# A change to a kernel

A Trainium2 kernel in Tile for eight cores. Each change is traced through the code before it is run; then its result is given, and at the end why.

## The inputs

From the reference program:

~~~python
D_MODEL = 1024
BATCH = 1
SEQ = 1024
DEPTH = 1
DEC_BATCH = 1
DEC_SEQ = 512
PAST_LEN = 128
MIX_WIDTH = D_MODEL
HEAD_DIM = 64
D_FOURIER = MIX_WIDTH // 2
D_LRU = MIX_WIDTH - D_FOURIER
N_FOURIER_HEADS = D_FOURIER // HEAD_DIM
N_LRU_HEADS = D_LRU // HEAD_DIM
D_IN = D_FOURIER + 2 * D_LRU
CONV_WIDTH = 4
CONV_PAD_LEFT = 2
CONV_PAD_RIGHT = CONV_WIDTH - 1 - CONV_PAD_LEFT
LRU_C = 8.0
D_FF = 4 * D_MODEL
N_MOD = 6
EPS = 1e-6
kernel_name = "hybrid_fnet_rglru_adaln_encoder"
_drawn_inputs = setup_float32
def setup_float32(seed: int = 0) -> dict:
    key = jax.random.key(0)
    ks = jax.random.split(key, 24)
    f32 = jnp.float32
    nrm = lambda k, shape, scale: (jax.random.normal(k, shape, f32) * scale).astype(f32)
    a0 = jax.random.uniform(ks[18], (DEPTH, 2, D_LRU), f32, 0.9, 0.999)
    return {
        "x_prompt": nrm(ks[0], (BATCH, SEQ, D_MODEL), 1.0),
        "x_sample": nrm(ks[1], (DEC_BATCH, DEC_SEQ, D_MODEL), 1.0),
        "c_prompt": nrm(ks[2], (BATCH, D_MODEL), 1.0),
        "c_sample": nrm(ks[3], (DEC_BATCH, D_MODEL), 1.0),
        "g_mix": 1.0 + nrm(ks[4], (DEPTH, D_MODEL), 0.02),
        "g_mlp": 1.0 + nrm(ks[5], (DEPTH, D_MODEL), 0.02),
        "w_mod": nrm(ks[6], (DEPTH, D_MODEL, N_MOD * D_MODEL), 0.5 * D_MODEL ** -0.5),
        "b_mod": nrm(ks[7], (DEPTH, N_MOD * D_MODEL), 0.02),
        "w_in": nrm(ks[8], (DEPTH, D_MODEL, D_IN), D_MODEL ** -0.5),
        "w_fourier": nrm(ks[9], (DEPTH, N_FOURIER_HEADS, HEAD_DIM, HEAD_DIM), HEAD_DIM ** -0.5),
        "conv_w": nrm(ks[10], (DEPTH, CONV_WIDTH, D_LRU), 0.5),
        "conv_b": nrm(ks[11], (DEPTH, D_LRU), 0.02),
        "w_rgate": nrm(ks[12], (DEPTH, 2, N_LRU_HEADS, HEAD_DIM, HEAD_DIM), HEAD_DIM ** -0.5),
        "b_rgate": nrm(ks[13], (DEPTH, 2, N_LRU_HEADS, HEAD_DIM), 0.02),
        "w_igate": nrm(ks[14], (DEPTH, 2, N_LRU_HEADS, HEAD_DIM, HEAD_DIM), HEAD_DIM ** -0.5),
        "b_igate": nrm(ks[15], (DEPTH, 2, N_LRU_HEADS, HEAD_DIM), 0.02),
        "lru_lambda": jnp.log(a0) - jnp.log1p(-a0),
        "w_out": nrm(ks[16], (DEPTH, MIX_WIDTH, D_MODEL), MIX_WIDTH ** -0.5),
        "w_ff1": nrm(ks[17], (DEPTH, D_MODEL, D_FF), D_MODEL ** -0.5),
        "w_ff2": nrm(ks[19], (DEPTH, D_FF, D_MODEL), D_FF ** -0.5),
        "g_final": 1.0 + nrm(ks[20], (D_MODEL,), 0.02),
    }
def setup_float32(seed=0):
    import zlib
    import numpy as np
    out = dict(_drawn_inputs(seed))
    spreads = {}
    factors = {'g_mix': 8.0,
     'g_mlp': 18.057,
     'conv_b': 3.863,
     'b_rgate': 23.038,
     'b_igate': 8.0,
     'g_final': 8.049}
    for name, (base, spread) in spreads.items():
        noise = np.random.default_rng([zlib.crc32(name.encode()), seed]).standard_normal(out[name].shape)
        drawn = base * np.exp(spread * noise) if base else spread * noise
        out[name] = __import__('jax').numpy.asarray(drawn.astype(out[name].dtype))
    for name, factor in factors.items():
        out[name] = (out[name] * factor).astype(out[name].dtype)
    return out
def setup_inputs():
    return {k: jnp.asarray(v).astype(jnp.bfloat16) for k, v in setup_float32(0).items()}
~~~

## The kernel

This version passes the check below.

~~~python
import numpy as np
import ml_dtypes
import concourse.bass as bass
from concourse import mybir
from concourse.masks import make_identity
ACT = mybir.ActivationFunctionType
ALU = mybir.AluOpType
BF = mybir.dt.bfloat16
F32 = mybir.dt.float32
EPS = 1e-6
AXES = ("core_a", "core_b", "hbm")
GROUPS = [list(range(8))]
RSQ = ACT.Sqrt
RT2 = float(np.sqrt(2.0))
def input_shard_spec():
    return {
        "x_prompt": (None, AXES, None),
        "x_sample": (None, AXES, None),
        "w_fourier": (None, AXES, None, None),
        "conv_w": (None, None, AXES),
        "conv_b": (None, AXES),
        "w_rgate": (None, None, AXES, None, None),
        "b_rgate": (None, None, AXES, None),
        "w_igate": (None, None, AXES, None, None),
        "b_igate": (None, None, AXES, None),
        "lru_lambda": (None, None, AXES),
    }
def _tables():
    s = np.arange(512)[:, None]
    f = np.concatenate([np.arange(0, 513, 2), np.arange(1, 512, 2)])[None, :]
    ang = 2 * np.pi * ((s * f) % 1024) / 1024
    c = (np.cos(ang) / 32).reshape(4, 128, 513).transpose(1, 0, 2).reshape(128, 2052)
    sn = (np.sin(ang) / 32).reshape(4, 128, 513).transpose(1, 0, 2).copy()
    sn[:, :, 256] = 0.0
    sn = sn.reshape(128, 2052)
    d = np.arange(64)
    a = 2 * np.pi * ((d[:, None] * d[None, :]) % 64) / 64
    c64 = np.concatenate([np.cos(a), np.cos(a), np.sin(a), np.sin(a)], axis=1) / 8
    b = ml_dtypes.bfloat16
    return c.astype(b), sn.astype(b), c64.astype(b), np.eye(128)[::-1].astype(b)
def kernel(tc, ins, outs):
    nc = tc.nc
    pid = nc.partition_id()
    V, S, G, T, SY = nc.vector, nc.scalar, nc.gpsimd, nc.tensor, nc.sync
    np_c, np_s, np_c64, np_j = _tables()
    d_c = nc.inline_tensor(np_c, name="dft_c")
    d_s = nc.inline_tensor(np_s, name="dft_s")
    d_c64 = nc.inline_tensor(np_c64, name="dft_c64")
    d_j = nc.inline_tensor(np_j, name="antiid")
    def after(i, j, sync=True):
        cls = mybir.DependencyClass.Sync if sync else mybir.DependencyClass.NoSync
        tc.add_manual_dep(i.ins, j.ins.name, mybir.DependencyInfo(cls, mybir.DependencyReason.DATA), reason="order")
    from contextlib import ExitStack
    with ExitStack() as es:
        cst = es.enter_context(tc.tile_pool(name="cst", bufs=1))
        big = es.enter_context(tc.tile_pool(name="big", bufs=1))
        def at(name, shape, dt, kb):
            return big.tile(list(shape), dt, name=name, tag=name, offset=int(kb * 1024))
        def ct(name, shape, dt):
            return cst.tile(list(shape), dt, name=name)
        wk = es.enter_context(tc.tile_pool(name="wk", bufs=2))
        psp = es.enter_context(tc.tile_pool(name="psp", bufs=1, space=bass.MemoryType.PSUM))
        NB = {"z": 2, "g": 4, "h": 2}
        def ps(tag="g", shape=(128, 512), dt=F32):
            return psp.tile(list(shape), dt, name="ps_" + tag, tag=tag, bufs=NB[tag])
        xin = [at("xin0", [128, 1024], BF, 44), at("xin1", [64, 1024], BF, 46)]
        cT = ct("cT", [128, 2, 8], BF)
        S.dma_start(out=cT[:, 0, :], in_=ins["c_prompt"][0].rearrange("(p t) -> p t", t=8))
        SY.dma_start(out=xin[1][:], in_=ins["x_sample"][0])
        SY.dma_start(out=xin[0][:], in_=ins["x_prompt"][0])
        SY.dma_start(out=cT[:, 1, :], in_=ins["c_sample"][0].rearrange("(p t) -> p t", t=8))
        wmod1 = at("wmod1", [128, 8, 256], BF, 32)
        wm = ins["w_mod"][0].rearrange("(p t) n -> p t n", t=8)
        S.dma_start(out=wmod1[:], in_=wm[:, :, bass.ds(pid * 256, 256)])
        bmod = ct("bmod", [1, 768], BF)
        SY.dma_start(out=bmod[:, 0:256], in_=ins["b_mod"][:, bass.ds(pid * 256, 256)])
        win = at("win", [128, 8, 192], BF, 104)
        for b in range(3):
            SY.dma_start(out=win[:, :, b * 64:(b + 1) * 64],
                         in_=ins["w_in"][0, :, bass.ds(pid * 64 + b * 512, 64)].rearrange("(t p) c -> p t c", p=128))
        sv = ct("sv", [8, 128], BF)
        gsrc = ct("gsrc", [24, 128], BF)
        c64 = ct("c64", [64, 256], BF)
        wf = ct("wf", [64, 64], BF)
        jj_ = ct("jj", [128, 128], BF)
        wgd = ct("wgd", [128, 2, 64], BF)
        SY.dma_start(out=gsrc[0:8, :], in_=ins["g_mix"][0].rearrange("(t p) -> t p", p=128))
        SY.dma_start(out=gsrc[8:16, :], in_=ins["g_mlp"][0].rearrange("(t p) -> t p", p=128))
        SY.dma_start(out=gsrc[16:24, :], in_=ins["g_final"].rearrange("(t p) -> t p", p=128))
        SY.dma_start(out=c64[:], in_=d_c64[:, :])
        SY.dma_start(out=wf[:], in_=ins["w_fourier"][0, 0])
        SY.dma_start(out=jj_[:], in_=d_j[:, :])
        SY.dma_start(out=bmod[:, 256:768], in_=ins["b_mod"][:, bass.ds(pid * 512 + 2048, 512)])
        V.memset(sv[:], 0.0)
        G.dma_start(out=sv[7:8, :], in_=ins["lru_lambda"].rearrange("o a d -> o (a d)"))
        G.dma_start(out=sv[0:4, 0:64], in_=ins["conv_w"][0])
        G.dma_start(out=sv[4:5, 0:64], in_=ins["conv_b"][:, :])
        G.dma_start(out=sv[5:6, :], in_=ins["b_rgate"][:, :, 0, :].rearrange("o a d -> o (a d)"))
        G.dma_start(out=sv[6:7, :], in_=ins["b_igate"][:, :, 0, :].rearrange("o a d -> o (a d)"))
        SY.dma_start(out=wgd[:, 0, :], in_=ins["w_rgate"][0, :, 0].rearrange("a d e -> (a d) e"))
        SY.dma_start(out=wgd[:, 1, :], in_=ins["w_igate"][0, :, 0].rearrange("a d e -> (a d) e"))
        ident = ct("ident", [128, 128], BF)
        make_identity(nc, ident[:])
        identf = ct("identf", [16, 16], F32)
        make_identity(nc, identf[:])
        identh = ct("identh", [128, 128], BF)
        V.tensor_scalar(identh[:], ident[:], 0.25, None, op0=ALU.mult)
        onesm = ct("onesm", [128, 128], BF)
        V.memset(onesm[:], 1.0 / 1024)
        epsc = ct("epsc", [128, 1], F32)
        V.memset(epsc[:], EPS)
        oneb = ct("oneb", [1, 2], BF)
        V.memset(oneb[:], 1.0)
        CN = [128, 64]
        CS = [slice(0, 128), slice(128, 192)]
        xP = at("xP", [128, 8, 8, 128], BF, 80)
        xS = at("xS", [128, 8, 8, 64], BF, 96)
        yA = [at("yAP", [128, 8, 128], BF, 145), at("yAS", [128, 8, 64], BF, 144)]
        mall1 = at("mall1", [16, 256], F32, 190.5)
        mall2 = at("mall2", [16, 512], F32, 191.5)
        cc_cm = tc.collective(replica_groups=GROUPS, sems=6,
                              shared_outs=[xP[:], xS[:], yA[0][:], yA[1][:], mall1[:], mall2[:]])
        cc = cc_cm.__enter__()
        warm = ct("warm", [128, 1], F32)
        S.activation(warm[:], epsc[:], RSQ)
        ssx = ct("ssx", [128, 2], F32)
        xh = [at("xh0", [128, 1024], BF, 48), at("xh1", [64, 1024], BF, 50)]
        xhT = [at("xhT0", [128, 8, 128], BF, 52), at("xhT1", [128, 8, 64], BF, 54)]
        xo = at("xo", [128, 8, 192], BF, 147)
        modrow1 = ct("modrow1", [2, 256], F32)
        rs_own = {}
        def norm(c):
            n = CN[c]
            if c:
                S.activation(xh[c][:], xin[c][:], ACT.Square, accum_out=ssx[0:n, c:c + 1])
            else:
                V.scalar_tensor_tensor(out=xh[c][:], in0=xin[c][:], scalar=1.0, in1=xin[c][:], op0=ALU.mult, op1=ALU.mult,
                                       accum_out=ssx[0:n, c:c + 1])
            rs_own[c] = S.activation(ssx[0:n, c:c + 1], ssx[0:n, c:c + 1], RSQ, scale=1.0 / 1024, bias=epsc[0:n, :])
            V.reciprocal(ssx[0:n, c:c + 1], ssx[0:n, c:c + 1])
            V.tensor_scalar(xh[c][:], xin[c][:], ssx[0:n, c:c + 1], None, op0=ALU.mult)
        def own(c):
            n = CN[c]
            p = ps("g", (128, 8, n), BF)
            for t in range(8):
                T.transpose(p[:, t, :], xh[c][:, t * 128:(t + 1) * 128], ident[0:n, 0:n])
            V.tensor_copy(xhT[c][:, 0:4], p[:, 0:4])
            (V.tensor_copy if c else (lambda o, i: S.activation(o, i, ACT.Copy)))(xhT[c][:, 4:8], p[:, 4:8])
            dst = (xP, xS)[c]
            return cc.remote_dma_broadcast_einops(dst[:], xhT[c][:], remote_sem=cc.sems[c], repeat="R p t f -> S p R t f")
        norm(1)
        norm(0)
        inc_s = own(1)
        sc = ct("sc", [128, 2, 8], F32)
        i0 = S.activation(sc[:], cT[:], ACT.Tanh, scale=0.5)
        for i in rs_own.values():
            after(i0, i, sync=False)
        cs = ct("cs", [128, 2, 8], F32)
        V.tensor_scalar(cs[:], cT[:], 0.5, None, op0=ALU.mult)
        sil = ct("sil", [128, 2, 8], BF)
        V.scalar_tensor_tensor(out=sil[:], in0=sc[:], scalar=1.0, in1=cs[:], op0=ALU.add, op1=ALU.mult)
        pm = ps("z", (2, 512))
        for t in range(8):
            T.matmul(pm[:, 0:256], lhsT=sil[:, :, t], rhs=wmod1[:, t, :], start=(t == 0), stop=False)
        T.matmul(pm[:, 0:256], lhsT=oneb[:], rhs=bmod[:, 0:256], start=False, stop=True)
        V.tensor_copy(modrow1[:], pm[:, 0:256])
        inc_m1 = cc.remote_dma_broadcast_einops(mall1[:], modrow1[:], remote_sem=cc.sems[2], repeat="R c n -> S (R c) n")
        inc_p = own(0)
        trig_p = cc.last_trigger
        cc.wait_inc(cc.sems[1], inc_s, acquire=[xS[:]])
        cc.wait_inc(cc.sems[2], inc_m1, acquire=[mall1[:]])
        cc.wait_inc(cc.sems[0], inc_p, acquire=[xP[:]])
        for c in (1, 0):
            n = CN[c]
            p = ps("g", (128, 8, n), BF)
            for t in range(8):
                T.transpose(p[:, t, :], xin[c][:, t * 128:(t + 1) * 128], ident[0:n, 0:n])
            S.activation(xo[:, :, CS[c]], p[:], ACT.Copy)
        loads = []
        def wload(out, in_):
            i = SY.dma_start(out=out, in_=in_)
            after(i, trig_p if len(loads) < 3 else loads[-3])
            loads.append(i)
        dft = [at("dftc", [128, 4, 513], BF, 113), at("dfts", [128, 4, 513], BF, 117.125)]
        wload(dft[0][:].rearrange("p a b -> p (a b)"), d_c[:, :])
        wload(dft[1][:].rearrange("p a b -> p (a b)"), d_s[:, :])
        wmod2 = at("wmod2", [128, 8, 512], BF, 181.5)
        for h in range(2):
            wload(wmod2[:, 4 * h:4 * h + 4, :], wm[:, 4 * h:4 * h + 4, bass.ds(pid * 512 + 2048, 512)])
        wout = at("wout", [128, 8, 1024], BF, 64)
        for h in range(2):
            for r in range(2):
                wload(wout[64 * h:64 * h + 64, 4 * r:4 * r + 4],
                      ins["w_out"][0, 512 * h + 256 * r:512 * h + 256 * r + 256, :].rearrange("(r p) n -> p r n", p=64))
        w1 = []
        w1s = ins["w_ff1"][0].rearrange("(t p) n -> p t n", p=128)
        def load_w1(lo, hi):
            for q in range(lo, hi):
                w1.append(at(f"w1_{q}", [128, 8, 256], BF, 4 * q))
                wload(w1[q][:], w1s[:, :, q * 256:(q + 1) * 256])
        load_w1(0, 10)
        V.tensor_copy(sv[0:5, 64:128], sv[0:5, 0:64])
        p_sv = ps("g", (128, 128), BF)
        T.transpose(p_sv[:, 0:8], sv[:], ident[0:8, 0:8])
        svc = ct("svc", [128, 8], F32)
        V.tensor_copy(svc[:], p_sv[:, 0:8])
        p_g = ps("g", (128, 128), BF)
        T.transpose(p_g[:, 0:24], gsrc[:], ident[0:24, 0:24])
        gall = ct("gall", [128, 24], F32)
        V.tensor_copy(gall[:], p_g[:, 0:24])
        dk = ct("dk", [128, 4], F32)
        V.tensor_copy(dk[0:64, :], svc[0:64, 0:4])
        V.tensor_copy(dk[64:128, :], svc[64:128, 0:4][:, ::-1])
        dg = ct("dg", [128, 4, 128], BF)
        for k in range(4):
            V.tensor_scalar(dg[:, k, :], ident[:], dk[:, k:k + 1], None, op0=ALU.mult)
        lab = ct("lab", [128, 4], F32)
        after(S.activation(lab[:, 0:1], svc[:, 7:8], ACT.Abs), i0, sync=False)
        S.activation(lab[:, 1:2], lab[:, 0:1], ACT.Exp, scale=-1.0)
        S.activation(lab[:, 2:3], lab[:, 1:2], ACT.Ln, bias=1.0)
        i2 = S.activation(warm[:], lab[:, 2:3], ACT.Tanh)
        hs = ct("hs", [128, 3], F32)
        V.tensor_scalar(lab[:, 3:4], svc[:, 7:8], -1.0, 0.0, op0=ALU.mult, op1=ALU.max)
        V.tensor_add(lab[:, 3:4], lab[:, 3:4], lab[:, 2:3])
        for k, f in enumerate((-4.0, 4.0, -8.0)):
            V.tensor_scalar(hs[:, k:k + 1], lab[:, 3:4], f, None, op0=ALU.mult)
        hb = ct("hb", [128, 2], F32)
        V.tensor_scalar(hb[:], svc[:, 5:7], 0.5, None, op0=ALU.mult)
        wri = ct("wri", [128, 2, 128], BF)
        V.memset(wri[:], 0.0)
        V.tensor_copy(wri[0:64, :, 0:64], wgd[0:64])
        V.tensor_copy(wri[64:128, :, 64:128], wgd[64:128])
        p_gm = ps("g")
        T.matmul(p_gm[:, 0:64], lhsT=c64[:, 0:128], rhs=wf[:], start=True, stop=True)
        T.matmul(p_gm[:, 64:128], lhsT=c64[:, 64:192], rhs=wf[:], start=True, stop=True)
        T.matmul(p_gm[:, 128:192], lhsT=c64[:, 128:256], rhs=wf[:], start=True, stop=True)
        GE = ct("GE", [128, 3, 128], BF)
        V.memset(GE[:], 0.0)
        for k, (o, sg) in enumerate(((0, 1.0), (128, -1.0), (128, 1.0))):
            V.tensor_scalar(GE[0:64, k, 0:64], p_gm[0:64, o:o + 64], sg, None, op0=ALU.mult)
            V.tensor_scalar(GE[64:128, k, 64:128], p_gm[64:128, o:o + 64], sg * RT2, None, op0=ALU.mult)
        GO = ct("GO", [128, 2, 64], BF)
        for k, sg in enumerate((-1.0, 1.0)):
            V.tensor_copy(GO[0:64, k, :], p_gm[0:64, 64:128])
            V.tensor_scalar(GO[64:128, k, :], p_gm[64:128, 64:128], sg, None, op0=ALU.mult)
        dummy = at("dummy", [128, 512], BF, 60)
        G.memset(dummy[:], 0.0)
        for _ in range(8):
            T.matmul(ps("z")[:], lhsT=ident[:], rhs=dummy[:], start=True, stop=True)
        p_m = ps("g")
        for j in range(2):
            T.transpose(p_m[:, j * 16:(j + 1) * 16], mall1[:, j * 128:(j + 1) * 128], identf[:])
        modT1 = ct("modT1", [128, 16, 2], F32)
        V.tensor_copy(modT1[:].rearrange("p (r j) c -> p j r c", j=2), p_m[:, 0:32].rearrange("p (j r c) -> p j r c", j=2, c=2))
        A1 = ct("A1", [128, 8, 2], F32)
        for c in (1, 0):
            V.scalar_tensor_tensor(out=A1[:, :, c], in0=modT1[:, 8:16, c], scalar=1.0, in1=gall[:, 0:8], op0=ALU.add, op1=ALU.mult)
        wsc = at("wsc", [128, 2, 8, 192], BF, 107)
        for c in (1, 0):
            for t in range(8):
                if c:
                    V.tensor_scalar(wsc[:, c, t, :], win[:, t, :], A1[:, t, c:c + 1], None, op0=ALU.mult)
                else:
                    S.activation(wsc[:, c, t, :], win[:, t, :], ACT.Copy, scale=A1[:, t, c:c + 1])
        xS2 = at("xS2", [128, 4, 8, 128], BF, 56)
        zt = at("zt", [128, 12, 192], BF, 121.25)
        fe = at("fe", [128, 4, 128], BF, 125.75)
        fo = at("fo", [128, 4, 64], BF, 126.75)
        U = [at("U0", [128, 1028], BF, 129), at("U1", [128, 516], BF, 131.0625)]
        ug = at("ug", [128, 1536], BF, 132.125)
        uc = at("uc", [128, 3, 512], BF, 135.125)
        hh = at("hh", [128, 3, 512], BF, 138.125)
        y = [at("yP", [128, 8, 128], BF, 141.125), at("yS", [128, 8, 64], BF, 189.5)]
        for c in range(2):
            L = (1024, 512)[c]
            V.memset(U[c][:, 0:2], 0.0)
            V.memset(U[c][:, L + 1:L + 4], 0.0)
        def z_pair(b):
            p = ps("z")
            for k in range(2):
                j = 2 * b + k
                c = j // 8
                if c:
                    V.tensor_copy(xS2[:, j - 8].rearrange("p t (r f) -> p r t f", r=2), xS[:, 2 * (j - 8):2 * (j - 8) + 2])
                for t in range(8):
                    lt = xP[:, j, t, :] if c == 0 else xS2[:, j - 8, t, :]
                    T.matmul(p[:, k * 192:(k + 1) * 192], lhsT=lt, rhs=wsc[:, c, t, :], start=(t == 0), stop=(t == 7))
            dst = zt[:, 2 * b:2 * b + 2, :].rearrange("p a b -> p (a b)")
            if b % 2:
                S.activation(dst, p[:, 0:384], ACT.Copy)
            else:
                V.tensor_copy(dst, p[:, 0:384])
        chain = {}
        tmpo = {2: (44, 46, 47, 49, 51, 53), 0: (152, 174, 154, 169, 172, 179), 1: (160, 175, 162, 164, 166, 176)}
        def to_channels(q):
            c = q // 2
            p_u, p_g = ps("g"), ps("g")
            for k in range(4):
                j = 4 * q + k
                jr = (7 - j) if c == 0 else (19 - j)
                T.matmul(p_u[0:64, k * 128:(k + 1) * 128], lhsT=zt[:, j, 64:128], rhs=ident[:], start=True, stop=True)
                T.matmul(p_u[64:128, k * 128:(k + 1) * 128], lhsT=zt[:, jr, 64:128], rhs=jj_[:], start=True, stop=True)
                T.matmul(p_g[64:128, k * 128:(k + 1) * 128], lhsT=zt[:, j, 128:192], rhs=ident[:], start=True, stop=True)
            o = 512 * (q % 2)
            S.activation(U[c][0:64, 2 + o:2 + o + 512], p_u[0:64, :], ACT.Identity, bias=bcol[0:64, c:c + 1])
            V.tensor_scalar(U[c][64:128, 1 + o:1 + o + 512], p_u[64:128, :], bcol[64:128, c:c + 1], None, op0=ALU.add)
            S.activation(ug[64:128, q * 512:(q + 1) * 512], p_g[64:128, :], ACT.Identity, bias=bcol[64:128, 4 + c:5 + c])
            gt = at(f"gt{q}", [128, 512], F32, {2: 40, 0: 42, 1: 60}[q])[64:128]
            u = ug[64:128, q * 512:(q + 1) * 512]
            G.tensor_mul(gt, u, u)
            G.tensor_scalar(gt, gt, 0.044715, 1.0, op0=ALU.mult, op1=ALU.add)
            G.tensor_mul(gt, gt, u)
            chain["g", q] = gt
        def lru_gates(q):
            c = q // 2
            o = 512 * (q % 2)
            p_c = ps("g")
            for k in range(4):
                T.matmul(p_c[:], lhsT=dg[:, k, :], rhs=U[c][:, o + k:o + k + 512], start=(k == 0), stop=(k == 3))
            V.tensor_scalar(uc[:, q, :], p_c[:], svc[:, 4:5], None, op0=ALU.add)
            b = tmpo[q]
            thr = at(f"thr{q}", [128, 512], F32, b[0])
            thi = at(f"thi{q}", [128, 512], BF, b[1])
            aa = at(f"aa{q}", [128, 512], F32, b[2])
            a2 = at(f"a2{q}", [128, 512], F32, b[3])
            tl = at(f"tl{q}", [128, 512], F32, b[4])
            gx = at(f"gx{q}", [128, 512], F32, b[5])
            for g, th in enumerate((thr, thi)):
                p_t = ps("g")
                T.matmul(p_t[:], lhsT=wri[:, g, :], rhs=uc[:, q, :], start=True, stop=True)
                i = S.activation(th[:], p_t[:], ACT.Tanh, scale=0.5, bias=hb[:, g:g + 1])
                if q != 2:
                    after(i, chain["sqrt", 2], sync=False)
            S.activation(aa[:], thr[:], ACT.Exp, scale=hs[:, 0:1], bias=hs[:, 0:1])
            if q == 1:
                S.activation(a2[:], thr[:], ACT.Exp, scale=hs[:, 2:3], bias=hs[:, 2:3])
            else:
                G.tensor_mul(a2[:], aa[:], aa[:])
            chain["exp", q] = S.activation(tl[:], thr[:], ACT.Tanh, scale=hs[:, 1:2], bias=hs[:, 1:2])
            V.scalar_tensor_tensor(out=gx[:], in0=thi[:], scalar=1.0, in1=uc[:, q, :], op0=ALU.add, op1=ALU.mult)
            V.scalar_tensor_tensor(out=a2[:], in0=a2[:], scalar=1.0, in1=tl[:], op0=ALU.add, op1=ALU.mult)
            V.tensor_scalar(a2[:], a2[:], 0.0, None, op0=ALU.max)
            chain[q] = (a2, gx, aa)
        def lru_scan(q):
            a2, gx, aa = chain[q]
            i = S.activation(a2[:], a2[:], ACT.Sqrt)
            for k in ((2,) if q == 2 else (0, 1)):
                after(i, chain["exp", k], sync=False)
                after(i, chain["tanh", k], sync=False)
            chain["sqrt", q] = i
            V.tensor_mul(gx[:], gx[:], a2[:])
            init = hh[:, 0, 511:512] if q == 1 else 0.0
            V.tensor_tensor_scan(hh[:, q, :], aa[:], gx[:], init, op0=ALU.mult, op1=ALU.add)
        def gelu(q):
            gt = chain["g", q]
            u = ug[64:128, q * 512:(q + 1) * 512]
            chain["tanh", q] = S.activation(gt, gt, ACT.Tanh, scale=0.7978845608028654)
            G.tensor_scalar(gt, gt, 1.0, None, op0=ALU.add)
            G.tensor_mul(u, gt, u)
        def lru_out(q):
            c = q // 2
            rq = (1, 0, 2)[q]
            p_h = ps("g")
            T.matmul(p_h[64:128, :], lhsT=identh[:, 0:64], rhs=hh[:, q, :], start=True, stop=False)
            T.matmul(p_h[64:128, :], lhsT=identh[:, 64:128], rhs=hh[:, rq, :][:, ::-1], start=False, stop=True)
            f = CN[c]
            ov = y[0][64:128, 4 * q:4 * q + 4, :] if c == 0 else y[1][64:128, :, :]
            V.tensor_mul(ov, p_h[64:128, :].rearrange("p (s f) -> p s f", f=f),
                         ug[64:128, q * 512:(q + 1) * 512].rearrange("p (s f) -> p s f", f=f))
        for b in (4, 5):
            z_pair(b)
        sh1 = ct("sh1", [128, 8, 2], BF)
        V.tensor_copy(sh1[:], modT1[:, 0:8, :])
        p_zb = ps("h")
        for t in range(8):
            T.matmul(p_zb[0:2, 0:192], lhsT=sh1[:, t, :], rhs=win[:, t, :], start=(t == 0), stop=(t == 7))
        zb = ct("zb", [2, 192], F32)
        V.tensor_copy(zb[:], p_zb[0:2, 0:192])
        p_bc = ps("h")
        for k, (o, lo) in enumerate(((64, 0), (64, 64), (0, 0), (0, 64), (128, 64))):
            T.matmul(p_bc[lo:lo + 64, 2 * (k // 2):2 * (k // 2) + 2], lhsT=zb[:, o:o + 64], rhs=identf[0:2, 0:2], start=True, stop=True)
        bcol = ct("bcol", [128, 6], F32)
        V.tensor_copy(bcol[:, 0:4], p_bc[:, 0:4])
        V.tensor_copy(bcol[64:128, 4:6], p_bc[64:128, 4:6])
        to_channels(2)
        lru_gates(2)
        gelu(2)
        lru_scan(2)
        for b in range(4):
            z_pair(b)
        to_channels(0)
        to_channels(1)
        lru_gates(0)
        lru_gates(1)
        uf = zt[:, :, 0:64]
        G.tensor_add(fe[:, :, 0:64], uf[:, 0:4], uf[:, 4:8])
        G.tensor_sub(fo[:], uf[:, 0:4], uf[:, 4:8])
        G.tensor_copy(fe[:, :, 64:128], uf[:, 8:12])
        p_e, p_d = ps("h"), ps("h")
        for k, p in enumerate((p_e, p_d)):
            for j in range(4):
                T.matmul(p[:, 0:257], lhsT=fe[:, j, :], rhs=dft[k][:, j, 0:257], start=(j == 0), stop=(j == 3))
        Eb = at("Eb", [128, 257], BF, 127.25)
        Ob = at("Ob", [128, 257], BF, 127.8125)
        EOb = at("EOb", [128, 256], BF, 128.375)
        S.activation(Eb[:], p_e[:, 0:257], ACT.Copy)
        S.activation(Ob[:], p_d[:, 0:257], ACT.Copy)
        V.scalar_tensor_tensor(out=Eb[0:64, 0:1], in0=bcol[0:64, 2:3], scalar=32.0, in1=p_e[0:64, 0:1], op0=ALU.mult, op1=ALU.add)
        V.scalar_tensor_tensor(out=Eb[64:128, 0:1], in0=bcol[64:128, 3:4], scalar=16.0, in1=p_e[64:128, 0:1], op0=ALU.mult, op1=ALU.add)
        p_o = ps("h")
        for k in range(2):
            for j in range(4):
                T.matmul(p_o[64 * k:64 * k + 64, 0:256], lhsT=fo[:, j, :], rhs=dft[k][:, j, 257:513], start=(j == 0), stop=(j == 3))
        S.activation(EOb[:], p_o[:, 0:256], ACT.Copy)
        p_f, p_r = ps("h"), ps("h")
        T.matmul(p_f[:, 0:256], lhsT=GE[:, 0, :], rhs=Eb[:, 0:256], start=True, stop=False)
        T.matmul(p_f[:, 0:256], lhsT=GE[:, 1, :], rhs=Ob[:, 0:256], start=False, stop=True)
        T.matmul(p_r[:, 0:256], lhsT=GE[:, 0, :], rhs=Eb[:, 1:257][:, ::-1], start=True, stop=False)
        T.matmul(p_r[:, 0:256], lhsT=GE[:, 2, :], rhs=Ob[:, 1:257][:, ::-1], start=False, stop=True)
        V.tensor_copy(y[1][0:64, 0:4, :], p_f[64:128, 0:256].rearrange("p (s f) -> p s f", f=64))
        V.tensor_copy(y[1][0:64, 4:8, :], p_r[64:128, 0:256].rearrange("p (s f) -> p s f", f=64))
        S.activation(y[0][0:64, 0:4, 0:128:2], p_f[0:64, 0:256].rearrange("p (s f) -> p s f", f=64), ACT.Copy)
        S.activation(y[0][0:64, 4:8, 0:128:2], p_r[0:64, 0:256].rearrange("p (s f) -> p s f", f=64), ACT.Copy)
        p_n = ps("h")
        T.matmul(p_n[0:64, 0:256], lhsT=GO[:, 0, :], rhs=EOb[:], start=True, stop=True)
        T.matmul(p_n[0:64, 256:512], lhsT=GO[:, 1, :], rhs=EOb[:, ::-1], start=True, stop=True)
        S.activation(y[0][0:64, :, 1:128:2], p_n[0:64, :].rearrange("p (s f) -> p s f", f=64), ACT.Copy)
        pm2 = ps("z", (2, 512))
        for t in range(8):
            T.matmul(pm2[:], lhsT=sil[:, :, t], rhs=wmod2[:, t, :], start=(t == 0), stop=False)
        T.matmul(pm2[:], lhsT=oneb[:], rhs=bmod[:, 256:768], start=False, stop=True)
        modrow2 = at("modrow2", [2, 512], F32, 48)
        S.activation(modrow2[:], pm2[:], ACT.Copy)
        inc_m2 = cc.remote_dma_broadcast_einops(mall2[:], modrow2[:], remote_sem=cc.sems[3], repeat="R c n -> S (R c) n")
        cc.wait_inc(cc.sems[3], inc_m2, acquire=[mall2[:]])
        p_m2 = ps("g")
        for j in range(4):
            T.transpose(p_m2[:, j * 16:(j + 1) * 16], mall2[:, j * 128:(j + 1) * 128], identf[:])
        modT2 = ct("modT2", [128, 32, 2], F32)
        V.tensor_copy(modT2[:].rearrange("p (r j) c -> p j r c", j=4), p_m2[:, 0:64].rearrange("p (j r c) -> p j r c", j=4, c=2))
        A2 = ct("A2", [128, 8, 2], F32)
        for c in range(2):
            V.scalar_tensor_tensor(out=A2[:, :, c], in0=modT2[:, 16:24, c], scalar=1.0, in1=gall[:, 8:16], op0=ALU.add, op1=ALU.mult)
        def a2a(c):
            inc = cc.remote_dma_broadcast_einops(yA[c][:], y[c][:], remote_sem=cc.sems[4 + c], rearrange="R p S f -> S p R f")
            cc.wait_inc(cc.sems[4 + c], inc, acquire=[yA[c][:]])
        lru_out(2)
        a2a(1)
        gelu(0)
        gelu(1)
        for q in (0, 1):
            lru_scan(q)
        load_w1(10, 16)
        lru_out(0)
        lru_out(1)
        a2a(0)
        wf2 = [at(f"wf2_{q}", [128, 32, 256], BF, 80 + 16 * q) for q in range(4)]
        w2s = ins["w_ff2"][0].rearrange("(f p) n -> p f n", p=128)
        for q in range(4):
            for h in range(4):
                wload(wf2[q][:, 8 * h:8 * h + 8, :], w2s[:, 8 * h:8 * h + 8, q * 256:(q + 1) * 256])
        x1 = [at("x1P", [128, 8, 128], F32, 152), at("x1S", [128, 8, 64], F32, 150)]
        ff = [at("ffP", [128, 32, 128], BF, 160), at("ffS", [128, 32, 64], BF, 156)]
        h2 = [at("h2P", [128, 8, 128], BF, 169), at("h2S", [128, 8, 64], BF, 168)]
        sq = [at("sqP", [128, 8, 128], BF, 172), at("sqS", [128, 8, 64], BF, 171)]
        xg = [at("xgP", [128, 8, 128], BF, 175), at("xgS", [128, 8, 64], BF, 174)]
        r2 = [ct("r2P", [128, 128], F32), ct("r2S", [128, 64], F32)]
        def mix_out(c):
            n = CN[c]
            per = 4
            p_s = ps("h", (128, n))
            for b in range(8 // per):
                p_x = ps("g", (128, per, n))
                ms = range(b * per, (b + 1) * per)
                for m in ms:
                    for r in range(8):
                        T.matmul(p_x[:, m % per, :], lhsT=wout[:, r, m * 128:(m + 1) * 128], rhs=yA[c][:, r, :], start=(r == 0), stop=(r == 7))
                for m in ms:
                    V.scalar_tensor_tensor(out=x1[c][:, m, :], in0=p_x[:, m % per, :], scalar=modT2[:, m, c:c + 1], in1=xo[:, m, CS[c]],
                                           op0=ALU.mult, op1=ALU.add)
                S.activation(sq[c][:, b * per:(b + 1) * per, :], x1[c][:, b * per:(b + 1) * per, :], ACT.Square)
                for m in ms:
                    T.matmul(p_s[:], lhsT=onesm[:], rhs=sq[c][:, m, :], start=(m == 0), stop=(m == 7))
            S.activation(r2[c][:], p_s[:], RSQ, bias=epsc[:])
            V.reciprocal(r2[c][:], r2[c][:])
            for m in range(8):
                t_ = wk.tile([128, n], F32, name="xr", tag=f"xr{c}")
                V.scalar_tensor_tensor(out=t_[:], in0=x1[c][:, m, :], scalar=A2[:, m, c:c + 1], in1=r2[c][:], op0=ALU.mult, op1=ALU.mult)
                S.activation(h2[c][:, m, :], t_[:], ACT.Identity, bias=modT2[:, 8 + m, c:c + 1])
        def ff1(c):
            n = CN[c]
            per = 512 // n
            for b in range(32 // per):
                p_f = ps("z", (128, per, n))
                for k in range(per):
                    f = b * per + k
                    for t in range(8):
                        T.matmul(p_f[:, k, :], lhsT=w1[f // 2][:, t, (f % 2) * 128:(f % 2) * 128 + 128], rhs=h2[c][:, t, :],
                                 start=(t == 0), stop=(t == 7))
                rl = wk.tile([128, per, n], BF, name="rl", tag="rl")
                S.activation(rl[:], p_f[:], ACT.Relu)
                V.tensor_mul(ff[c][:, b * per:(b + 1) * per, :], rl[:], rl[:])
        for c in (1, 0):
            mix_out(c)
            ff1(c)
        pq = [ps("z"), ps("z")]
        po = [ps("h", (128, 1024), BF), ps("h", (64, 1024), BF)]
        pend = []
        def flush():
            while pend:
                pend.pop(0)()
        def ff2(c, q):
            n = CN[c]
            for k in range(2):
                m = 2 * q + k
                p_x = ps("g", (128, n))
                for f in range(32):
                    T.matmul(p_x[:], lhsT=wf2[q][:, f, k * 128:(k + 1) * 128], rhs=ff[c][:, f, :], start=(f == 0), stop=(f == 31))
                V.scalar_tensor_tensor(out=x1[c][:, m, :], in0=p_x[:], scalar=modT2[:, 24 + m, c:c + 1], in1=x1[c][:, m, :],
                                       op0=ALU.mult, op1=ALU.add)
                S.activation(sq[c][:, m, :], x1[c][:, m, :], ACT.Square)
                V.tensor_scalar(xg[c][:, m, :], x1[c][:, m, :], gall[:, 16 + m:17 + m], None, op0=ALU.mult)
                flush()
                def tail(c=c, n=n, m=m):
                    T.transpose(po[c][:, m * 128:(m + 1) * 128], xg[c][:, m, :], ident[:])
                    T.matmul(pq[c][0:n, 0:1], lhsT=sq[c][:, m, :], rhs=onesm[:, 0:1], start=(m == 0), stop=(m == 7))
                pend.append(tail)
        rf = ct("rf", [128, 2], F32)
        yo = [at("yo0", [128, 1024], BF, 177), at("yo1", [64, 1024], BF, 179)]
        def fin(c):
            flush()
            n = CN[c]
            S.activation(rf[0:n, c:c + 1], pq[c][0:n, 0:1], RSQ, bias=epsc[0:n, :])
            V.reciprocal(rf[0:n, c:c + 1], rf[0:n, c:c + 1])
            V.tensor_scalar(yo[c][:, 0:512], po[c][:, 0:512], rf[0:n, c:c + 1], None, op0=ALU.mult)
            S.activation(yo[c][:, 512:1024], po[c][:, 512:1024], ACT.Copy, scale=rf[0:n, c:c + 1])
        for c, q in ((0, 0), (1, 0), (0, 1), (1, 1), (1, 2), (1, 3)):
            ff2(c, q)
        fin(1)
        for q in (2, 3):
            ff2(0, q)
        fin(0)
        cc_cm.__exit__(None, None, None)
        ya = [at("ya0", [128, 8, 1024], BF, 0), at("ya1", [64, 8, 1024], BF, 16)]
        with tc.collective(replica_groups=GROUPS, shared_outs=[ya[0][:], ya[1][:]], sems=2) as c2:
            for c in (1, 0):
                inc = c2.remote_dma_broadcast_einops(ya[c][:], yo[c][:], remote_sem=c2.sems[c], repeat="R p f -> S p R f")
                c2.wait_inc(c2.sems[c], inc, acquire=[ya[c][:]])
                SY.dma_start(out=outs[c][0].rearrange("(r p) f -> p r f", p=CN[c]), in_=ya[c][:])
~~~

## The check

Each version is built for the chip and then run in the instruction-level simulator with its race detector on. The run must end, and the outputs must be finite and agree with the reference within bounds. A version can fail by a data race, a semaphore race, a deadlock, NaN or inf, wrong values, a read of memory that it has not written, or a refusal by the build. The simulator fills memory that was never written with NaN and refuses most reads of bytes that still belong to an earlier tile. Tile gives a tile its slot at its first write; tiles of one tag take their slots in the order in which the code first writes them, while other ready work may be reordered; a deadlock over slots is found when the kernel is built. The race detector takes semaphore waits and drains, with what follows from them, as order. Queue order serves between TensorE's matmuls and transposes, except in the row-tile case below; on another engine it does not order a compute instruction's write after an earlier compute instruction's read, whatever the distance. It also counts as data races, when nothing orders them, two engines on one PSUM bank and 32-partition quadrant, reads included; two matmuls from different row tiles of one tiling mode into one bank and quadrant; and two Pool instructions in which different Q7 cores both read or both write the same 16 partitions, the cores being counted from each operand's start partition. A wait on an engine's compute instruction covers its earlier compute instructions. Most reads of SBUF or PSUM bytes last written under another tensor's name are refused, padding included.

## Change 1, to the kernel above

~~~diff
--- before.py
+++ after.py
@@ -63,15 +63,19 @@
         NB = {"z": 2, "g": 4, "h": 2}
         def ps(tag="g", shape=(128, 512), dt=F32):
             return psp.tile(list(shape), dt, name="ps_" + tag, tag=tag, bufs=NB[tag])
+        epsc = ct("epsc", [128, 1], F32)
+        V.memset(epsc[:], EPS)
+        warm = ct("warm", [128, 1], F32)
+        i_w = S.activation(warm[:], epsc[:], RSQ)
         xin = [at("xin0", [128, 1024], BF, 44), at("xin1", [64, 1024], BF, 46)]
         cT = ct("cT", [128, 2, 8], BF)
-        S.dma_start(out=cT[:, 0, :], in_=ins["c_prompt"][0].rearrange("(p t) -> p t", t=8))
         SY.dma_start(out=xin[1][:], in_=ins["x_sample"][0])
         SY.dma_start(out=xin[0][:], in_=ins["x_prompt"][0])
-        SY.dma_start(out=cT[:, 1, :], in_=ins["c_sample"][0].rearrange("(p t) -> p t", t=8))
         wmod1 = at("wmod1", [128, 8, 256], BF, 32)
         wm = ins["w_mod"][0].rearrange("(p t) n -> p t n", t=8)
-        S.dma_start(out=wmod1[:], in_=wm[:, :, bass.ds(pid * 256, 256)])
+        SY.dma_start(out=wmod1[:], in_=wm[:, :, bass.ds(pid * 256, 256)])
+        after(S.dma_start(out=cT[:, 0, :], in_=ins["c_prompt"][0].rearrange("(p t) -> p t", t=8)), i_w, sync=False)
+        after(S.dma_start(out=cT[:, 1, :], in_=ins["c_sample"][0].rearrange("(p t) -> p t", t=8)), i_w, sync=False)
         bmod = ct("bmod", [1, 768], BF)
         SY.dma_start(out=bmod[:, 0:256], in_=ins["b_mod"][:, bass.ds(pid * 256, 256)])
         win = at("win", [128, 8, 192], BF, 104)
@@ -107,8 +111,6 @@
         V.tensor_scalar(identh[:], ident[:], 0.25, None, op0=ALU.mult)
         onesm = ct("onesm", [128, 128], BF)
         V.memset(onesm[:], 1.0 / 1024)
-        epsc = ct("epsc", [128, 1], F32)
-        V.memset(epsc[:], EPS)
         oneb = ct("oneb", [1, 2], BF)
         V.memset(oneb[:], 1.0)
         CN = [128, 64]
@@ -121,14 +123,12 @@
         cc_cm = tc.collective(replica_groups=GROUPS, sems=6,
                               shared_outs=[xP[:], xS[:], yA[0][:], yA[1][:], mall1[:], mall2[:]])
         cc = cc_cm.__enter__()
-        warm = ct("warm", [128, 1], F32)
-        S.activation(warm[:], epsc[:], RSQ)
         ssx = ct("ssx", [128, 2], F32)
         xh = [at("xh0", [128, 1024], BF, 48), at("xh1", [64, 1024], BF, 50)]
         xhT = [at("xhT0", [128, 8, 128], BF, 52), at("xhT1", [128, 8, 64], BF, 54)]
         xo = at("xo", [128, 8, 192], BF, 147)
         modrow1 = ct("modrow1", [2, 256], F32)
-        rs_own = {}
+        rs_own, last_tr = {}, {}
         def norm(c):
             n = CN[c]
             if c:
@@ -143,7 +143,7 @@
             n = CN[c]
             p = ps("g", (128, 8, n), BF)
             for t in range(8):
-                T.transpose(p[:, t, :], xh[c][:, t * 128:(t + 1) * 128], ident[0:n, 0:n])
+                last_tr[c] = T.transpose(p[:, t, :], xh[c][:, t * 128:(t + 1) * 128], ident[0:n, 0:n])
             V.tensor_copy(xhT[c][:, 0:4], p[:, 0:4])
             (V.tensor_copy if c else (lambda o, i: S.activation(o, i, ACT.Copy)))(xhT[c][:, 4:8], p[:, 4:8])
             dst = (xP, xS)[c]
@@ -161,7 +161,8 @@
         V.scalar_tensor_tensor(out=sil[:], in0=sc[:], scalar=1.0, in1=cs[:], op0=ALU.add, op1=ALU.mult)
         pm = ps("z", (2, 512))
         for t in range(8):
-            T.matmul(pm[:, 0:256], lhsT=sil[:, :, t], rhs=wmod1[:, t, :], start=(t == 0), stop=False)
+            i = T.matmul(pm[:, 0:256], lhsT=sil[:, :, t], rhs=wmod1[:, t, :], start=(t == 0), stop=False)
+            after(i, last_tr[1], sync=False)
         T.matmul(pm[:, 0:256], lhsT=oneb[:], rhs=bmod[:, 0:256], start=False, stop=True)
         V.tensor_copy(modrow1[:], pm[:, 0:256])
         inc_m1 = cc.remote_dma_broadcast_einops(mall1[:], modrow1[:], remote_sem=cc.sems[2], repeat="R c n -> S (R c) n")
@@ -179,25 +180,27 @@
         loads = []
         def wload(out, in_):
             i = SY.dma_start(out=out, in_=in_)
-            after(i, trig_p if len(loads) < 3 else loads[-3])
+            after(i, trig_p if len(loads) < 4 else loads[-4])
             loads.append(i)
         dft = [at("dftc", [128, 4, 513], BF, 113), at("dfts", [128, 4, 513], BF, 117.125)]
-        wload(dft[0][:].rearrange("p a b -> p (a b)"), d_c[:, :])
-        wload(dft[1][:].rearrange("p a b -> p (a b)"), d_s[:, :])
+        for k in range(2):
+            wload(dft[0][:, 2 * k:2 * k + 2].rearrange("p a b -> p (a b)"), d_c[:, k * 1026:(k + 1) * 1026])
+            wload(dft[1][:, 2 * k:2 * k + 2].rearrange("p a b -> p (a b)"), d_s[:, k * 1026:(k + 1) * 1026])
         wmod2 = at("wmod2", [128, 8, 512], BF, 181.5)
-        for h in range(2):
-            wload(wmod2[:, 4 * h:4 * h + 4, :], wm[:, 4 * h:4 * h + 4, bass.ds(pid * 512 + 2048, 512)])
+        for h in range(4):
+            wload(wmod2[:, 2 * h:2 * h + 2, :], wm[:, 2 * h:2 * h + 2, bass.ds(pid * 512 + 2048, 512)])
         wout = at("wout", [128, 8, 1024], BF, 64)
         for h in range(2):
-            for r in range(2):
-                wload(wout[64 * h:64 * h + 64, 4 * r:4 * r + 4],
-                      ins["w_out"][0, 512 * h + 256 * r:512 * h + 256 * r + 256, :].rearrange("(r p) n -> p r n", p=64))
+            for r in range(4):
+                wload(wout[64 * h:64 * h + 64, 2 * r:2 * r + 2],
+                      ins["w_out"][0, 512 * h + 128 * r:512 * h + 128 * r + 128, :].rearrange("(r p) n -> p r n", p=64))
         w1 = []
         w1s = ins["w_ff1"][0].rearrange("(t p) n -> p t n", p=128)
         def load_w1(lo, hi):
             for q in range(lo, hi):
                 w1.append(at(f"w1_{q}", [128, 8, 256], BF, 4 * q))
-                wload(w1[q][:], w1s[:, :, q * 256:(q + 1) * 256])
+                for h in range(2):
+                    wload(w1[q][:, 4 * h:4 * h + 4], w1s[:, 4 * h:4 * h + 4, q * 256:(q + 1) * 256])
         load_w1(0, 10)
         V.tensor_copy(sv[0:5, 64:128], sv[0:5, 0:64])
         p_sv = ps("g", (128, 128), BF)
@@ -243,7 +246,7 @@
         for k, sg in enumerate((-1.0, 1.0)):
             V.tensor_copy(GO[0:64, k, :], p_gm[0:64, 64:128])
             V.tensor_scalar(GO[64:128, k, :], p_gm[64:128, 64:128], sg, None, op0=ALU.mult)
-        dummy = at("dummy", [128, 512], BF, 60)
+        dummy = at("dummy", [128, 512], BF, 40)
         G.memset(dummy[:], 0.0)
         for _ in range(8):
             T.matmul(ps("z")[:], lhsT=ident[:], rhs=dummy[:], start=True, stop=True)
@@ -332,10 +335,7 @@
                 if q != 2:
                     after(i, chain["sqrt", 2], sync=False)
             S.activation(aa[:], thr[:], ACT.Exp, scale=hs[:, 0:1], bias=hs[:, 0:1])
-            if q == 1:
-                S.activation(a2[:], thr[:], ACT.Exp, scale=hs[:, 2:3], bias=hs[:, 2:3])
-            else:
-                G.tensor_mul(a2[:], aa[:], aa[:])
+            (G if q == 2 else V).tensor_mul(a2[:], aa[:], aa[:])
             chain["exp", q] = S.activation(tl[:], thr[:], ACT.Tanh, scale=hs[:, 1:2], bias=hs[:, 1:2])
             V.scalar_tensor_tensor(out=gx[:], in0=thi[:], scalar=1.0, in1=uc[:, q, :], op0=ALU.add, op1=ALU.mult)
             V.scalar_tensor_tensor(out=a2[:], in0=a2[:], scalar=1.0, in1=tl[:], op0=ALU.add, op1=ALU.mult)
@@ -355,8 +355,7 @@
             gt = chain["g", q]
             u = ug[64:128, q * 512:(q + 1) * 512]
             chain["tanh", q] = S.activation(gt, gt, ACT.Tanh, scale=0.7978845608028654)
-            G.tensor_scalar(gt, gt, 1.0, None, op0=ALU.add)
-            G.tensor_mul(u, gt, u)
+            V.scalar_tensor_tensor(out=u, in0=gt, scalar=1.0, in1=u, op0=ALU.add, op1=ALU.mult)
         def lru_out(q):
             c = q // 2
             rq = (1, 0, 2)[q]
@@ -385,16 +384,14 @@
         to_channels(2)
         lru_gates(2)
         gelu(2)
-        lru_scan(2)
         for b in range(4):
             z_pair(b)
         to_channels(0)
         to_channels(1)
-        lru_gates(0)
-        lru_gates(1)
+        lru_scan(2)
         uf = zt[:, :, 0:64]
-        G.tensor_add(fe[:, :, 0:64], uf[:, 0:4], uf[:, 4:8])
-        G.tensor_sub(fo[:], uf[:, 0:4], uf[:, 4:8])
+        V.tensor_add(fe[:, :, 0:64], uf[:, 0:4], uf[:, 4:8])
+        V.tensor_sub(fo[:], uf[:, 0:4], uf[:, 4:8])
         G.tensor_copy(fe[:, :, 64:128], uf[:, 8:12])
         p_e, p_d = ps("h"), ps("h")
         for k, p in enumerate((p_e, p_d)):
@@ -425,6 +422,15 @@
         T.matmul(p_n[0:64, 0:256], lhsT=GO[:, 0, :], rhs=EOb[:], start=True, stop=True)
         T.matmul(p_n[0:64, 256:512], lhsT=GO[:, 1, :], rhs=EOb[:, ::-1], start=True, stop=True)
         S.activation(y[0][0:64, :, 1:128:2], p_n[0:64, :].rearrange("p (s f) -> p s f", f=64), ACT.Copy)
+        def a2a_send(c):
+            inc = cc.remote_dma_broadcast_einops(yA[c][:], y[c][:], remote_sem=cc.sems[4 + c], rearrange="R p S f -> S p R f")
+            cc.wait_inc(cc.sems[4 + c], inc, acquire=[yA[c][:]])
+        lru_out(2)
+        a2a_send(1)
+        lru_gates(0)
+        lru_gates(1)
+        gelu(0)
+        gelu(1)
         pm2 = ps("z", (2, 512))
         for t in range(8):
             T.matmul(pm2[:], lhsT=sil[:, :, t], rhs=wmod2[:, t, :], start=(t == 0), stop=False)
@@ -441,24 +447,17 @@
         A2 = ct("A2", [128, 8, 2], F32)
         for c in range(2):
             V.scalar_tensor_tensor(out=A2[:, :, c], in0=modT2[:, 16:24, c], scalar=1.0, in1=gall[:, 8:16], op0=ALU.add, op1=ALU.mult)
-        def a2a(c):
-            inc = cc.remote_dma_broadcast_einops(yA[c][:], y[c][:], remote_sem=cc.sems[4 + c], rearrange="R p S f -> S p R f")
-            cc.wait_inc(cc.sems[4 + c], inc, acquire=[yA[c][:]])
-        lru_out(2)
-        a2a(1)
-        gelu(0)
-        gelu(1)
         for q in (0, 1):
             lru_scan(q)
         load_w1(10, 16)
         lru_out(0)
         lru_out(1)
-        a2a(0)
+        a2a_send(0)
         wf2 = [at(f"wf2_{q}", [128, 32, 256], BF, 80 + 16 * q) for q in range(4)]
         w2s = ins["w_ff2"][0].rearrange("(f p) n -> p f n", p=128)
         for q in range(4):
-            for h in range(4):
-                wload(wf2[q][:, 8 * h:8 * h + 8, :], w2s[:, 8 * h:8 * h + 8, q * 256:(q + 1) * 256])
+            for h in range(8):
+                wload(wf2[q][:, 4 * h:4 * h + 4, :], w2s[:, 4 * h:4 * h + 4, q * 256:(q + 1) * 256])
         x1 = [at("x1P", [128, 8, 128], F32, 152), at("x1S", [128, 8, 64], F32, 150)]
         ff = [at("ffP", [128, 32, 128], BF, 160), at("ffS", [128, 32, 64], BF, 156)]
         h2 = [at("h2P", [128, 8, 128], BF, 169), at("h2S", [128, 8, 64], BF, 168)]
~~~

### Trace

1. The diff, in order.
- `epsc`, `warm` and the first Sqrt move to the top; their later copies go.
- `wmod1` moves from the ACT queue to SY. Both `cT` loads go on ACT behind `i_w`, without a semaphore.
- `last_tr[1]` holds the last transpose of `own(1)`; the eight `pm` matmuls get NoSync edges to it.
- `wload` looks back 4 instead of 3; dft, wmod2, wout, w1 and wf2 loads are cut finer.
- `dummy` moves from 60 to 40 KiB.
- `a2` for q=0,1 is squared on Vector; gelu's two Pool operations become one Vector operation; `fe`/`fo` arithmetic moves to Vector.
- `lru_scan(2)` goes after `to_channels(1)`. `lru_out(2)`, the exchange for c=1, gates 0/1 and gelu 0/1 are placed after the Fourier part and before `pm2`.

2. Start. `V.memset(epsc[:], EPS)` comes before `i_w = S.activation(warm[:], epsc[:], RSQ)`, and `norm` reads the same `epsc` later. `after(S.dma_start(...), i_w, sync=False)` goes from a later ACT instruction to an earlier ACT one, so the edge points forward. `cT[:, 0, :]` and `cT[:, 1, :]` are both filled before the Tanh reads `cT[:]`. SY already takes `bass.ds(pid * 256, 256)` for `bmod`, so its use for `wmod1` adds no new kind of operand.

3. Is `last_tr[1]` set when `pm` is traced? `own(1)` runs before the `pm` loop, and its t=7 transpose is the value left. The edge joins two TensorE instructions in program order: no cycle. `own(0)` fills key 0 only afterwards, which nothing reads.

4. Do the split loads cover every byte once?
- dft: each row is 4·513 = 2052; k=0 takes 0:1026, k=1 takes 1026:2052, and `dft[0][:, 2:4]` flattens to 1026. Shapes match.
- wmod2: h=0 gives t 0:2, h=3 gives 6:8.
- wout, h=1, r=3: rows 512+384 = 896 to 1024, split as r=2, p=64, into `wout[64:128, 6:8]`. The old r=1 load covered rows 768..1023 into 4:8, the same mapping.
- w1: t 0:4 and 4:8. wf2: h=7 gives 28:32 of 32.
All full.

5. Window of four: load 0..3 follow `trig_p`, load 4 follows load 0, load n follows n−4. Every edge points to an earlier SY transfer. Destinations are disjoint pieces, so more transfers in flight touch no common bytes.

6. `dummy` is [128,512] bf16, 1 KiB, at 40..41. Neighbours: wmod1 32..36, w1_8 32..36, w1_9 36..40, xin0 from 44. Later tenants are gt2 (40..42) and w1_10 (40..44). Question: Pool's memset of `dummy` covers 128 partitions, so partitions 64–127 belong to cores 4–7 counted from its start, while `G.tensor_mul(gt, u, u)` on `[64:128]` uses cores 0–3. Both write the same bytes at 40..41. Consecutive Pool instructions are no barrier between Q7 cores, as the Trainium skill states on its GPSIMD page. What orders them: the eight dummy matmuls wait for the memset. gt2's first multiply reads `ug`, written by ACT from `p_g`, whose matmuls are later on TensorE, and the Trainium skill's TensorE page has matmuls complete in program order. The multiply therefore follows the memset through TensorE and ACT. Closed.

7. Leaving 60..61: xS2 spans 56..64 and gt1 60..62. xS2 is last read in `z_pair(5)`, gt1 is first written in `to_channels(1)`, after it; Tile's release of xS2 stands between them.

8. Vector replacements. `V.scalar_tensor_tensor(out=u, in0=gt, scalar=1.0, in1=u, ...)` computes (gt+1)·u, the old pair's result. Both inputs are SBUF and start at partition 64, one quadrant. It is in place elementwise, with equal element positions. `V.tensor_mul(a2, aa, aa)` replaces exp of twice the exponent: hs column 2 is −8 against column 0's −4, so the square is the same quantity. `uf[:, 0:4]` and `uf[:, 4:8]` start at partition 0. `fe[:, :, 0:64]` by Vector and `fe[:, :, 64:128]` by Pool are disjoint bytes, and the `p_e` matmuls depend on both.

9. Moved blocks: are dictionary entries present?
- `lru_scan(2)` needs `chain["exp",2]`, `chain["tanh",2]`, `chain[2]`: from `lru_gates(2)` and `gelu(2)`, earlier.
- `lru_gates(0)` needs `chain["sqrt",2]`: set by `lru_scan(2)`, now before it.
- `lru_scan(0)` needs exp and tanh of 0 and 1: gates and gelu 0/1 precede.
- `a2a_send` is defined before its first call, and `lru_out(2)` has hh[:,2] from the scan.
ACT order edges are thus tanh/exp 2 → sqrt 2 → gate tanh 0/1 → sqrt 0/1, acyclic.

10. Storage over the move. aa2 is 47..49 and a2_2 49..51; modrow2 is 48..50, still first written after `lru_scan(2)`. Gate temporaries 0/1 lie in 152..156, 160..168, 169..171, 172..181, clear of xo (147..150), yA (144..147) and wmod2 (from 181.5). Their successors x1P, ffP, h2P, sqP, xgP, xgS, yo0 and yo1 are written later. For example x1P's Vector write over aa0 follows matmuls on yA[0], which follow the exchange of y[0], which follows `lru_out`, which follows the scan reading aa0. w1_10..15 still come after gelu and scans, so releases of gt2, gt0, gt1 exist.

11. PSUM and exchanges. In tag g the order is p_u/p_g pairs, `lru_out(2)`'s tile, four gate pairs' tiles, p_m2, outputs; each tile is drained by code that does not need a later g tile. Tag z: pm2 follows the z_pairs. Tag h is untouched in order. The send for c=1 uses sems[5], modulation sems[3], c=0 sems[4]: one transfer each. Every core sends c=1 before waiting on it, and only then sends m2, so no core waits for a peer's later step. y[1] rows 0:64 come from p_f/p_r and 64:128 from `lru_out(2)`, both ahead of the send.

12. Weighing. No fault was reached. The riskiest new access is gt2's Pool write over `dummy`'s bytes at 40 KiB with shifted cores, closed by the dummy matmuls and the `p_g` → `ug` chain. The forecast is that the version ends with correct values.

Verdict before the run: it passes the check (chance of passing: 86 in 100).

### Result

The version passed the check.

## Why change 1 passed

A near version deadlocked:

~~~text
concourse.bass_interp.DeadlockException: Deadlock detected!
Tile dummy_359 (needed by I-360, InstMemset from kernel.py::250) is waiting for a slot of tag 'dummy' (without tag= or offset=, a tile's tag is its name) of pool 'big' (bufs=1); live tiles on the bytes of that tag's free slots: w1_9_305.
If tiles on the same bytes must be live at the same time, give one of them other bytes, for example with offset= or a larger ring window.
Core 0, ins I-362, InstMatmult from kernel.py::252 deadlocked waiting for instruction I-360, InstMemset from kernel.py::250 to complete in instruction I-362
[cut]
~~~

From that version to this one:

~~~diff
--- before.py
+++ after.py
@@ -247,5 +247,5 @@
             V.tensor_copy(GO[0:64, k, :], p_gm[0:64, 64:128])
             V.tensor_scalar(GO[64:128, k, :], p_gm[64:128, 64:128], sg, None, op0=ALU.mult)
-        dummy = at("dummy", [128, 512], BF, 36)
+        dummy = at("dummy", [128, 512], BF, 40)
         G.memset(dummy[:], 0.0)
         for _ in range(8):
~~~

The easiest place to break is the moved scratch tile, `dummy = at("dummy", [128, 512], BF, 40)`. `load_w1(0, 10)` stands earlier and gives w1_q the bytes from 4·q KiB; at 4 KiB each, w1_9 holds 36..40. Those weights stay live until `ff1` reads them for both streams. At 40, `dummy` takes 40..41, just past w1_9.

The near version put it at 36. Its message says the memset of `dummy` waits for a slot whose bytes w1_9 holds, and a dummy `T.matmul` waits for that memset. The rest follows from the code: `ff1`'s matmuls on w1_9 write `ps("z")` tiles, as the dummy matmuls do, and tiles of one tag take their slots in the order in which the code first writes them; so they come behind the dummy matmuls, and w1_9 cannot be released. The message prints the first two waits; this last link is read from the code.

The rule, from the message: live tiles on the same bytes make a new tile wait for its slot. At 40 the later tenants, gt2 (40..42) and w1_10 (40..44), are written after the dummy matmuls. gt2's first Pool multiply needs `ug`, which comes from later matmuls, and `load_w1(10, 16)` stands after `gelu`. The kernel before the change used 60, clear of w1_0 to w1_9, the w1 tiles loaded before it; w1_15, at 60..64, comes only with `load_w1(10, 16)`.

On a chip. No chip run of this version is shown, and a pass in the simulator leaves that open.

The trace in hindsight. The forecast was right. Step 6 decided it: its spans, w1_9 at 36..40 and `dummy` at 40..41, show the tiles apart, but it asks only about Pool cores and never about a wait for a slot, the fault of the near version.

Step 11 is false in "four gate pairs' tiles": `lru_gates(0)` and `lru_gates(1)` take one `p_c` and two `p_t` each, six g tiles, and the list leaves out the three of `lru_gates(2)`. It is also false in "before waiting on it, and only then sends m2": `cc.wait_inc` holds no engine by default, so no core waits there. Step 5's "Every edge points to an earlier SY transfer" does not hold for the first four loads, whose edge goes to `trig_p`, the trigger of `own(0)`'s send. Step 8's "replaces exp of twice the exponent" is true only for q=1; for q=0 the old code already squared `aa`, on Pool.

The pass settles, for the simulator, the doubts on window, slots and exchanges.

To carry over. When a scratch tile moves to another offset, add up the spans of every tile written before it and still to be read, and check that none shares its bytes if their last reads queue behind the scratch tile's own users.
